# A change to a kernel

A Trainium2 kernel in raw Bass. Each change is traced through the code before it is run; then its result is given, and at the end why.

## The inputs

From the reference program:

~~~python
D_MODEL = 2048
BATCH = 1
SEQ = 512
DEPTH = 1
D_M = D_MODEL
N_M_HEADS = 8
M_V_DIM = D_M // N_M_HEADS
M_QK_DIM = M_V_DIM // 2
D_QK = N_M_HEADS * M_QK_DIM
D_G = D_MODEL
N_G_HEADS = 8
G_DIM = D_G // N_G_HEADS
D_MIX = D_M + D_G
CHUNK = 128
CONV_W = 4
EPS = 1e-6
COL_SIZES = (D_QK, D_QK, D_M, D_M, D_M, N_M_HEADS, N_M_HEADS, D_G, D_G, D_G)
D_IN = sum(COL_SIZES)
_first_inputs = first_inputs
_narrow_inputs = first_inputs
DEPTH_2 = 2
N_META = 16
D_MIX_2 = D_MODEL
CONV_W_2 = D_MIX_2 // 4
CONV_K = 31
HEAD_DIM = 64
N_HEADS = (D_MIX_2 // 2) // HEAD_DIM
N_KV = 4
GROUP = N_HEADS // N_KV
ATT_W = N_HEADS * HEAD_DIM
KV_W = N_KV * HEAD_DIM
WINDOW = 128
BLOCK = 128
ROT_DIM = HEAD_DIM // 4
ROPE_THETA = 500000.0
LRU_W = D_MIX_2 // 4
LRU_HEADS = 8
LRU_HEAD_DIM = LRU_W // LRU_HEADS
LRU_CONV_K = 4
LRU_C = 8.0
IN_WIDTHS = (CONV_W_2, CONV_W_2, CONV_W_2,
             ATT_W, KV_W, KV_W, ATT_W,
             LRU_W, LRU_W)
IN_TOTAL = sum(IN_WIDTHS)
LN_EPS = 1e-5
def setup_inputs(seed=0):
    out = dict(first_inputs(seed))
    for name, value in second_inputs(seed + 1).items():
        if name != "x":
            out[name + "_2"] = value
    return out
def setup_inputs(seed=0):
    import zlib
    import numpy as np
    out = dict(_drawn_inputs(seed))
    spreads = {}
    factors = {'ln_in_g_2': 2.855,
     'conv_dw_b_2': 8.0,
     'conv_ln_g_2': 52.567,
     'conv_ln_b_2': 53.044,
     'conv_pw_b_2': 38.531,
     'attn_sinks_2': 47.819,
     'lru_conv_b_2': 7.919,
     'lru_ba_2': 196.26,
     'lru_bx_2': 64.0,
     'ln_in_b_2': 3.76}
    for name, (base, spread) in spreads.items():
        noise = np.random.default_rng([zlib.crc32(name.encode()), seed]).standard_normal(out[name].shape)
        drawn = base * np.exp(spread * noise) if base else spread * noise
        out[name] = __import__('jax').numpy.asarray(drawn.astype(out[name].dtype))
    for name, factor in factors.items():
        out[name] = (out[name] * factor).astype(out[name].dtype)
    return out
~~~

## The kernel

This version passes the check below. Parts that the changes do not touch are left out, as marked.

~~~python
from contextlib import ExitStack
import numpy as np
import concourse.bass as bass
from concourse import mybir
F32 = mybir.dt.float32
F32R = mybir.dt.float32r
ACT = mybir.ActivationFunctionType
ALU = mybir.AluOpType
AX = mybir.AxisListType
ds = bass.ds
P = 128
D = 2048
KT = D // P
S = 512
# ... lines 15 to 102 left out
def program(nc, a, out):
# ... lines 104 to 116 left out
    with ExitStack() as ctx:
# ... lines 118 to 131 left out
        ps = ctx.enter_context(nc.psum_tensor("ps", [P, 8, 512], F32))
# ... lines 133 to 143 left out
        ident = r0.take("ident", [P, P])
# ... lines 145 to 347 left out
        ln_local, ln_mean, mu_ok, ln_m2, ln_mm, ln_rt, ln_t, y_full = (
            sem("ln_local"), sem("ln_mean"), sem("mu_ok"), sem("ln_m2"), sem("ln_mm"), sem("ln_rt"), sem("ln_t"), sem("y_full"))
# ... lines 350 to 394 left out
        def _(sp):
# ... lines 396 to 486 left out
        def _(pool):
# ... lines 488 to 615 left out
        def _(pe):
# ... lines 617 to 677 left out
            for i in range(ST):
                pe.wait_ge(part_in[i], 16)
                for g in range(4):
# ... lines 681 to 684 left out
                    for k in range(4):
                        d = 4 * g + k
                        last = pe.transpose(ps[:, 4 + g, k * P:(k + 1) * P], xn[:, i, d * P:(d + 1) * P], ident[:])
# ... lines 688 to 690 left out
            pe.transpose(ps[:, 0, 0:P], prow[:, 0, :], ident[:])
            pe.transpose(ps[:, 1, 0:ROWS1], prow[0:ROWS1, 1, :], ident[0:ROWS1, 0:ROWS1]).then_inc(par_tr, 1)
            def scaled(d):
# ... lines 694 to 699 left out
                for i in range(ST):
                    if d == 0:
                        if i == ST - 1:
                            for _ in range(12):
                                pe.transpose(ps[:, 3, 0:P], ident[:], ident[:])
                        pe.wait_ge(xs_ready, i + 1)
                    last = pe.transpose(ps[:, 2 + d % 6, i * P:(i + 1) * P], xs[:, i, d * P:(d + 1) * P], ident[:])
# ... lines 707 to 725 left out
            for h in range(H):
                last = pe.transpose(ps[:, 4 + h // 4, h % 4 * P:(h % 4 + 1) * P], ws[:, h, :], ident[:])
# ... lines 728 to 773 left out
            for h in range(PLAIN):
# ... lines 775 to 778 left out
                if h == 0:
                    pe.wait_ge(g_m, 1)
                    for i in range(ST):
                        last = pe.transpose(ps[:, 7, i * H:(i + 1) * H], gz[0:H, i * P:(i + 1) * P], ident[0:H, 0:H])
# ... lines 783 to 785 left out
            with pe.Fori(PLAIN, H) as h:
                s = S_SGU + 3 * h - 3 * PLAIN
                def turn_v(i):
# ... lines 789 to 792 left out
                    for n in range(ST):
                        for c in range(2):
                            last = pe.transpose(ps[:, 4 + n // 2, (n % 2) * DV + c * P:(n % 2) * DV + (c + 1) * P],
                                                vgf[:, c, n * P:(n + 1) * P], ident[:])
# ... lines 797 to 802 left out
            with pe.Fori(0, H) as h:
# ... lines 804 to 812 left out
                def values(i):
                    if i == B_S2:
                        pe.wait_ge(c21, s + 3)
                        pe.wait_ge(c12, s + 3)
                        pe.wait_ge(p_done, ST * h + ST)
                        for n in range(ST):
                            for c in range(2):
                                last = pe.transpose(ps[:, 6 + n // 2, (n % 2) * DV + c * P:(n % 2) * DV + (c + 1) * P],
                                                    vf[:, c, n * P:(n + 1) * P], ident[:])
                        last.then_inc(v_tr, 1)
                    if i == B_S3:
                        pe.wait_ge(vv_ok, h + 1)
                        for c in range(2):
                            for j in range(ST):
                                pe.matmul(ps[:, 4 + c, j * P:S], vv[:, j, c * P:(c + 1) * P], pj[:, shift[j]:shift[j] + S - j * P],
                                          start=(j == 0), stop=(j == ST - 1))
                        pe.wait_ge(den_ready, h + 1)
                        pe.matmul(ps[:, 6, :], ones[:], rd[:], start=True, stop=True).then_inc(pv_m, 1)
                def squares(i):
                    if i != B_A11:
                        return
                    pe.wait_ge(sq_sum, h + 1)
                    pe.matmul(ps[:, 7, :], ones[:], sq[:, 0, :], start=True, stop=True).then_inc(ms_mm, 1)
                for u, hook in enumerate((None, scores, values, squares)):
                    unit_blocks(s + u, banks_mlstm(u), [(7 * u + i) % 4 for i in range(7)], hook)
            passed_blocks = NBLOCK
            pe.wait_ge(c12, S_END + 1)
            for d in range(PLAIN_G):
                unit(U_OUT_G + d, KT)
            pe.wait_ge(ym_done, H + 1)
            for e in range(8 - PLAIN_G):
                unit_blocks(S_END + e, banks_out(e), SLOT_G)
            passed_blocks = NBLOCK_G
            LAST = KT - EARLY
            last_squares = lambda n, q: LAST * (2 * q + 2 if n == 0 else 4 * n + q + 1)
            def norm_mean(n, q):
                c = span(n)[q]
                bank = ps[:, 4 + q, 0:c.stop - c.start]
                pe.wait_ge(ln_local, 2 * n + q + 1)
                pe.matmul(bank, early[:], dif[:, c], start=True, stop=False)
                for d in range(EARLY, KT):
                    last = pe.matmul(bank, ones[:], res[:, d, c], start=False, stop=(d == KT - 1))
                last.then_inc(ln_mean, 1)
            def norm_var(n, q):
                c = span(n)[q]
                w = c.stop - c.start
                bank = ps[:, 6 + q, 0:w]
                if n == 0:
                    pe.wait_ge(sq_last, last_squares(n, q) - LAST)
                    for d in range(LAST):
                        pe.matmul(bank, ones[:], fsq[:, d, H0 - w:H0], start=(d == 0), stop=False)
                pe.wait_ge(ln_m2, 2 * n + q + 1)
                pe.matmul(bank, ones[:], dsqs[:, c], start=(n > 0), stop=False)
                pe.wait_ge(sq_last, last_squares(n, q))
                for d in range(LAST):
                    last = pe.matmul(bank, ones[:], csl[:, d, 0:w], start=False, stop=(d == LAST - 1))
                last.then_inc(ln_mm, 1)
            def product(U, m, bank, tok, fill=None, end=None, hook=None):
                dst = ps[:, bank, 0:tok.stop - tok.start]
                for j in range(4):
                    if fill is not None:
                        arrive(U, m, j, fill)
                    for kt in range(4):
                        k = 4 * j + kt
                        last = three(dst, k, None, tok, m, j, kt, k == 0, k == KT - 1)
                    if end:
                        end(j, last)
                    if hook:
                        hook(4 * m + j)
            def unit_half(U, fill, tok, banks, free=None, hook=None):
                for m in range(2):
                    begin(U, m)
                    if free:
                        free(m)
                    product(U, m, banks[m], tok, fill, lambda j, last: end_piece(U, m, j, last), hook)
            def finish(n, U, fill, toks):
                unit_half(U, fill, toks[0], (0, 2))
                for m in range(2):
                    begin(U + 1, m)
                    def end(j, last):
                        if j == 3:
                            last.then_inc(half_done, 1)
                    product(U + 1, m, 1 + 2 * m, toks[0], fill, end)
                def stats(i):
                    if i == 1:
                        norm_mean(n, 0)
                    if i == 3:
                        norm_var(n, 0)
                for m in range(2):
                    product(U + 1, m, 2 * m, toks[1], None, lambda j, last: end_piece(U + 1, m, j, last), stats)
                unit_half(U + 2, fill, toks[1], (1, 3), lambda m: pe.wait_ge(half_evac, 2 * n + m + 1))
            unit(U_OUT_M, 2 * KT, tok=slice(NM, L))
            for n in (c11, c12, c21):
                pe.wait_ge(n, S_GEND + 1)
            pe.wait_ge(meta_in, 16)
            for d in range(KT):
                last = pe.transpose(ps[:, 5, d * NM:(d + 1) * NM], mnat[:, d * P:(d + 1) * P], ident[0:NM, 0:NM])
            last.then_inc(meta_tr, 1)
            with pe.Fori(1, 6) as d:
                unit(U_OUT_M + d, 2 * KT, tok=slice(NM, L))
            finish(0, U_OUT_M + 6, 2 * KT, (slice(NM, H0), COLS[1]))
            def sum_features(src, n, bank, parts):
                for d in range(n):
                    for q, c in enumerate(parts):
                        last = pe.matmul(ps[:, bank + q, 0:c.stop - c.start], ones[:], src(d)[:, c],
                                         start=(d == 0), stop=(d == n - 1))
                return last
            for l in range(LAYERS):
                U = U_LAYER + N_LAYER * l
                fill0 = (3 + 3 * l) * KT
                fill = fill0 + KT
                real = l + 1 == LAYERS
                parts = (REAL,) if real else (slice(0, LH), slice(LH, L))
                def stats(i):
                    if i == 4:
                        norm_mean(l, 1)
                    if i == 7:
                        norm_var(l, 1)
                unit_half(U + O_K, fill0, COLS[0], (0, 2), hook=stats)
                unit_tokens(U + O_V, fill0, 0, [
                    [(ps[:, 1, 0:256], 0), (ps[:, 1, 256:512], NM), (ps[:, 3, 0:256], NM + P)],
                    [(ps[:, 0, 0:256], H0), (ps[:, 0, 256:512], H0 + P)]], later=KT)
                def parameters(i):
                    if i == 3:
                        pe.wait_ge(pl_in, 16 * 12 * (l + 1))
                        pe.transpose(ps[:, 4, 0:P], prow2[:, 0, :], ident[:])
                        pe.transpose(ps[:, 5, 0:ROWS_L2], prow2[0:ROWS_L2, 1, :], ident[0:ROWS_L2, 0:ROWS_L2]).then_inc(pl_tr, 1)
                unit_half(U + O_K2, fill, COLS[1], (1, 2), hook=parameters)
                def rotate_k():
                    pe.wait_ge(evac, 2 * (U + O_K2) + 2)
                    pe.wait_ge(shape_in, 48 * (l + 1))
                    pe.wait_ge(pl_ok, l + 1)
                    for t in range(2):
                        for q in range(2):
                            last = pe.matmul(ps[:, 4 + 2 * t + q, 0:LH], rot[:], krw[:, t, q * LH:(q + 1) * LH], start=True, stop=True)
                        last.then_inc(rotk_mm, 1)
                unit(U + O_GRP, fill, wide=True, hook=lambda n: rotate_k() if n == 1 else None, real=(real, real))
                def group(g, ending=None):
                    V = U + O_GRP + 4 * g
                    G = NKV * l + g
                    A = NH * l + GROUP * g
                    def rotate(t):
                        if t == 0:
                            pe.wait_ge(evac, 2 * V + 2)
                            pe.wait_ge(k_roped, 2 * (l + 1))
                            pe.wait_ge(r_act, 2 * G)
                            pe.wait_ge(o_taken, 2 * G)
                            if not real:
                                pe.wait_ge(mo_ready, 2 * G)
                        for q, c in enumerate(parts):
                            last = pe.matmul(ps[:, 4 + 2 * t + q, 0:c.stop - c.start], rot[:], qrw[:, t, c], start=True, stop=True)
                        last.then_inc(rot_mm, 1)
                    def score(i, n):
                        q = qrw[:, i // 2, :]
                        bank = 4 + n % 2
                        if n == 0 and i == 0:
                            pe.wait_ge(rope_done, 2 * G + 2)
                            pe.wait_ge(kz_ready, G + 1)
                        pe.wait_ge(s_taken, 4 * A + 4 * i + n + 1)
                        tq = NM + n * BLK
                        w = NM + (2 if n else 1) * BLK
                        last = pe.matmul(ps[:, bank, 0:w], q[:, tq:tq + BLK], kz[:, i % 2, max(n - 1, 0), 0:w],
                                         start=True, stop=True)
                        if n == 0 and not real:
                            last = pe.matmul(ps[:, bank, 160:160 + NM], q[:, 0:BLK], kz[:, i % 2, 0, 0:NM],
                                             start=True, stop=True)
                        last.then_inc(s_done, 1)
                    def turn(i, n):
                        if n < 2:
                            pe.wait_ge((p_first, p_ready)[n], A + i + 1)
                        pe.wait_ge(pt_evac, 4 * A + 4 * i + n)
                        if n == 1 and i == 2 and not real:
                            meta_queries(0)
                        c0 = NM if n == 0 else P1 + (n - 1) * (NM + 2 * BLK)
                        pe.transpose(ps[:, 6, 0:BLK], pb[:, i % 2, c0:c0 + BLK], ident[:])
                        if n > 0:
                            pe.transpose(ps[:, 6, BLK:2 * BLK], pb[:, i % 2, c0 + NM:c0 + NM + BLK], ident[:])
                            c0 += BLK
                        last = pe.transpose(ps[:, 6, 2 * BLK:3 * BLK], pb[:, i % 2, c0 + NM:c0 + NM + BLK], ident[:])
                        if n == 0 and not real:
                            last = pe.matmul(ps[:, 6, 3 * BLK:3 * BLK + NM], pb[:, i % 2, 0:BLK], ident[:, 0:NM],
                                             start=True, stop=True)
                        last.then_inc(pt_done, 1)
                    def meta_queries(c):
                        y = y2[:, ds(Y_ATT + 2 * g + c, 1), S:S + NM].squeeze(1)
                        return pe.matmul(ps[:, 6, 3 * BLK + 2 * NM:3 * BLK + 3 * NM], vm[:], y, start=True, stop=True)
                    def value_pair(c):
                        pe.wait_ge(o_taken, 2 * G + c)
                        if c == 0:
                            pe.wait_ge(vz_ready, G + 1)
                        pe.wait_ge(pt_evac, 4 * A + 8 * c + 8)
                        for b in range(ST):
                            e = min(b + 2, ST)
                            for h in range(2):
                                pe.matmul(ps[h * HD:(h + 1) * HD, 7, b * BLK:e * BLK], vz[:, b, :],
                                          pts[h][:, 2 * b * BLK:(b + e) * BLK], start=(b == 0),
                                          stop=False, skip_group_check=True)
# ... lines 1010 to 1086 left out
            def turn_residual(n):
# ... lines 1088 to 1091 left out
                for e in range(2):
                    for i in range(ST):
                        last = pe.transpose(ps[:, 4 + 2 * (n % 2) + e, i * P:(i + 1) * P],
                                            res[:, 2 * d + e, NM + i * P:NM + (i + 1) * P], ident[:])
# ... lines 1096 to 1138 left out
        def _(act):
# ... lines 1140 to 1159 left out
            act.dma_start(ident[:], consts[:, K_IDENT:K_IDENT + P]).then_inc(ident_in, 16)
# ... lines 1161 to 1776 left out
        def _(dve):
# ... lines 1778 to 2659 left out
~~~

## The check

Each version is built for the chip and then run in the instruction-level simulator with its race detector on. The run must end, and the outputs must be finite and agree with the reference within bounds. A version can fail by a data race, a semaphore race, a deadlock, NaN or inf, wrong values, a read of memory that it has not written, or a refusal by the build. The simulator fills memory that was never written with NaN and refuses most reads of bytes that still belong to an earlier tile.

## Change 1, to the kernel above

~~~diff
--- before.py
+++ after.py
@@ -893,7 +893,10 @@
                         if j == 3:
                             last.then_inc(half_done, 1)
                     product(U + 1, m, 1 + 2 * m, toks[0], fill, end)
+                IDLE = {1: 16, 2: 16}
                 def stats(i):
+                    for _ in range(IDLE.get(i, 0)):
+                        pe.transpose(ps[:, 4, 0:P], ident[:], ident[:])
                     if i == 1:
                         norm_mean(n, 0)
                     if i == 3:
~~~

### Trace

1. The diff has one hunk, inside `finish(n, U, fill, toks)` on the PE queue.
   - It adds a dictionary `IDLE = {1: 16, 2: 16}`.
   - It adds a loop at the head of `stats(i)` that issues `IDLE.get(i, 0)` transposes of `ident` into `ps[:, 4, 0:P]`, which is bank 4, columns 0 to 127, all 128 partitions.
   - No semaphore is waited on or incremented by the new lines.

2. Legality of the operand. The kernel already issues `pe.transpose(ps[:, 3, 0:P], ident[:], ident[:])` in the first phase, with the same shapes and the same source. The output is 128 columns of fp32, 512 bytes, inside one 2 KiB bank. `ident` is loaded by `act.dma_start(ident[:], ...)` and is used by PE transposes much earlier, for example `pe.transpose(ps[:, 0, 0:P], prow[:, 0, :], ident[:])`, and again by the `mnat` transposes just before `finish(0, ...)`. The operands are sound, and no new space is taken.

3. When the hook runs. `stats` is passed to `product(U + 1, m, 2 * m, toks[1], None, ..., stats)`, and `product` calls `hook(4 * m + j)` after each group of four `kt` steps. For m = 0 the values are i = 0, 1, 2, 3; for m = 1 they are 4 to 7. The new work therefore falls at i = 1 (m = 0, j = 1) and i = 2 (m = 0, j = 2). Nothing is added at i = 0 or from 3 on. The open accumulation of this product is in bank 2 * m = 0 at those moments, so bank 4 does not clear its written-bits.

4. The trip i = 1. Sixteen transposes go into bank 4, then `norm_mean(n, 0)` runs. There `bank = ps[:, 4 + q, 0:c.stop - c.start]` is bank 4 for q = 0, then `pe.wait_ge(ln_local, 2 * n + q + 1)`, then a matmul with `start=True`. Do the transposes spoil the mean? In value they do not: the start matmul follows on the same engine and overwrites. But they stand before the wait on `ln_local`, so if that wait is what frees bank 4 from its earlier reader, they now precede it. Which earlier reader of bank 4 is pending here lies in lines left out, so this place stays open.

5. The end of `norm_mean`. With d from EARLY to KT - 1, the last matmul carries `last.then_inc(ln_mean, 1)`. The result in bank 4, for columns 0 to w - 1 of `span(n)[0]`, has to be taken by another engine after `ln_mean` rises, since PE cannot read PSUM. The `mean` read is in the Scalar or Vector block, left out, but nothing else can consume the bank.

6. The trip i = 2. Is the mean already read when the new transposes write? Between the matmul that raises `ln_mean` and the first transpose at i = 2, the PE queue holds the four `kt` steps of j = 2 and the `end_piece` call. `fill` is None, so `arrive` is skipped, and no `begin` stands between. The printed lines show no wait there. The transposes then write `ps[:, 4, 0:P]`, the first 128 columns of the mean, with nothing from the reader ordering them.

7. Could a later wait cover it? `norm_var(n, 0)` waits on `ln_m2` with 2 * n + 1, which plausibly stands after the mean's reading, but it is called at i = 3, after the sixteen writes. A wait that follows the writes orders nothing before them. The PE's in-order completion of matmuls orders the transposes only after `norm_mean`'s own matmuls, not after the other engine's read.

8. What this means on the chip. The Trainium skill states that a TensorE write and a VectorE or ScalarE read in one bank and quadrant at the same time is a `PSUM_COLLISION`, to be guarded by semaphores per bank. Here the reader starts once `ln_mean` is raised, while PE proceeds towards the transposes. If PE gets there first, the mean of 128 tokens is replaced by identity columns; if they overlap, it is a collision. Either is an unordered pair of accesses to the same bytes.

9. Other effects. No increment is added, so counts of `ln_mean`, `ln_mm` and `half_done` are unchanged, and no cycle of waits arises. The bank 6 sums of `norm_var` are not touched.

10. Forecast. The unordered write of bank 4 at i = 2 against the read of the mean holds on every schedule, already in `finish(0, ...)`, and a race detector should report it before any wrong value is compared. The possible earlier conflict at i = 1 would be of the same kind.

Verdict before the run: it fails with a data race (chance of passing: 4 in 100).

### Result

The version failed with a data race.

~~~text
PsumBankConflict: PSUM bank conflict (core 0): Activation READ(ps) and the earlier PE WRITE(ps) both use PSUM bank 4, partitions 0-31, and nothing orders them: the earlier instruction is PE instruction #11714 and engine Activation is only synchronized with PE instructions through #11695.
Prior Instruction I-6450 :  PE Matmult out=[dt.float32@ps_set+2048:[[4096, 128], [1, 128]]] in=[dt.float32@ident_57_set:[[128, 128], [1, 128]], dt.float32@ident_57_set:[[128, 128], [1, 128]]] start_tensor_calc=True stop_tensor_calc=True is_transpose=True tile_size=(128, 128) tile_position=(0, 0) 
Current Instruction I-18706 : ACT Activation wait:S[ln_mean]>=1 out=[dt.float32@norm_mean_bc_153_set:[[528, 128], [1, 272]]] in=[dt.float32@ps_set+2048:[[4096, 128], [1, 272]], 0, 0.00048828125, 0] func=ActivationFunctionType.Copy  update:S[mu_ok]++1
~~~

## Trying a fix

Step 6 found this fault: its transposes at i = 2 are the earlier PE write, and the Activation waiting on `ln_mean` >= 1 is the mean's reader of bank 4. PE #11714 lies beyond #11695, the last PE instruction known to Activation. The i = 2 filler needs another bank.

~~~diff
--- before.py
+++ after.py
@@ -897,5 +897,5 @@
                 def stats(i):
                     for _ in range(IDLE.get(i, 0)):
-                        pe.transpose(ps[:, 4, 0:P], ident[:], ident[:])
+                        pe.transpose(ps[:, 4 if i == 1 else 2, 0:P], ident[:], ident[:])
                     if i == 1:
                         norm_mean(n, 0)
~~~

At i = 2 the filler now writes bank 2, whose next user is the m = 1 product, starting afresh on the same queue. Its earlier contents likely went into `res`, which `norm_mean` has already read, so their reader should be ordered. The risk is a left-out second reader of bank 2, or a pending reader of bank 4 at i = 1 in a later `finish`. Both seem unlikely; all counts stay unchanged. Chance of passing: 85 in 100.

The patched version passed the check.

The run bears out the forecast for bank 2 at i = 2 and for bank 4 at i = 1, on this build and not on a chip. That bank 2's reader is ordered earlier was a guess at left-out lines. The patch cures the fault, adds no wait and keeps all 32 transposes of each `finish` call; only the bank of the second sixteen changes. A wait on `mu_ok` before them would likely also serve, at the price of more order.

## Why change 1 failed

The rule, from the Trainium skill's PSUM page, is that accesses of two engines to one bank and quadrant need a semaphore between them; queue order on PE does not hold back a write for Activation's read. Before the change, the printed lines put no PE write to bank 4 between `norm_mean(n, 0)` and `pe.wait_ge(ln_m2, 2 * n + q + 1)`, a wait that likely follows that read.

A chip can be harmed (not run): a TensorE write at the same time as a ScalarE read there raises `PSUM_COLLISION` and can give wrong data; a transpose landing first replaces the mean with identity columns.

The trace in hindsight. Steps 6 and 7 decided it, and both hold: no wait is printed between the raise of `ln_mean` and the transposes at i = 2, and the wait on `ln_m2` comes only at i = 3.

The message settles step 5's open reader as Activation. Step 4's doubt about i = 1 is settled for this check: the patched version keeps those sixteen transposes in bank 4 and passes, so no earlier reader of that bank was left unordered. Step 6 also leaned on the unprinted bodies of `three` and `end_piece` holding no covering wait; the message bears that out.

To carry over. When matmuls or transposes are added to the PE queue, check every access by another engine to the PSUM bank and quadrants that they write. Semaphores must order each such access against the new write, and the read of an earlier result must be waited for, directly or through other engines, before the write rather than after it.
